# A change to a kernel

A Trainium2 kernel in raw Bass. Each change is traced through the code before it is run; then its result is given, and at the end why.

## The inputs

From the reference program:

~~~python
D_MODEL = 1024
BATCH = 1
SEQ = 1024
DEPTH = 1
HEAD_DIM = 64
QBLK = 128
RMS_EPS = 1e-6
NEG = -1e30
FORCE = 1e30
A_HEADS = 4
A_QK = HEAD_DIM // 2
A_V = HEAD_DIM
B_HEADS = 4
B_KV = 2
B_WINDOW = 128
C_HEADS = 8
C_KV = 2
CMP_LEN = 32
CMP_STRIDE = 16
CMP_HID = 128
SLC_LEN = 64
SLC_TOPN = 8
SLC_QBLK = 64
C_WINDOW = 512
A_W = A_HEADS * A_V
B_W = B_HEADS * HEAD_DIM
C_W = C_HEADS * HEAD_DIM
D_MIX = A_W + B_W + C_W
KV_B = B_KV * HEAD_DIM
KV_C = C_KV * HEAD_DIM
N_GATES = 3 * C_HEADS
SPLIT_SIZES = (A_W, A_W, A_W, A_W, B_W, KV_B, KV_B, B_W, C_W, KV_C, KV_C, KV_C, KV_C, KV_C, KV_C, N_GATES, C_W)
IN_COLS = 4 * A_W + 2 * B_W + 2 * KV_B + 2 * C_W + 6 * KV_C + N_GATES
kernel_name = 'hybrid_diffattn_swa_nsa_parallel_heads'
_drawn_inputs = setup_inputs
def setup_inputs(seed: int = 0) -> dict:
    key = jax.random.key(seed)
    ks = jax.random.split(key, 17)
    f32 = jnp.float32
    nrm = lambda k, shape, sc: jax.random.normal(k, shape, dtype=f32) * sc
    return {
        'x': nrm(ks[0], (BATCH, SEQ, D_MODEL), 1.0),
        'norm_w': 1.0 + nrm(ks[1], (DEPTH, D_MODEL), 0.02),
        'w_in': nrm(ks[2], (DEPTH, D_MODEL, IN_COLS), D_MODEL ** -0.5),
        'w_out': nrm(ks[3], (DEPTH, D_MIX, D_MODEL), D_MIX ** -0.5),
        'diff_lq1': nrm(ks[4], (DEPTH, A_QK), 0.1),
        'diff_lk1': nrm(ks[5], (DEPTH, A_QK), 0.1),
        'diff_lq2': nrm(ks[6], (DEPTH, A_QK), 0.1),
        'diff_lk2': nrm(ks[7], (DEPTH, A_QK), 0.1),
        'diff_subln': 1.0 + nrm(ks[8], (DEPTH, A_V), 0.02),
        'sinks': nrm(ks[9], (DEPTH, B_HEADS), 1.0),
        'cmp_pe_k': nrm(ks[10], (DEPTH, CMP_LEN, HEAD_DIM), 0.1),
        'cmp_pe_v': nrm(ks[11], (DEPTH, CMP_LEN, HEAD_DIM), 0.1),
        'cmp_wk1': nrm(ks[12], (DEPTH, CMP_LEN * HEAD_DIM, CMP_HID), (CMP_LEN * HEAD_DIM) ** -0.5),
        'cmp_wk2': nrm(ks[13], (DEPTH, CMP_HID, HEAD_DIM), CMP_HID ** -0.5),
        'cmp_wv1': nrm(ks[14], (DEPTH, CMP_LEN * HEAD_DIM, CMP_HID), (CMP_LEN * HEAD_DIM) ** -0.5),
        'cmp_wv2': nrm(ks[15], (DEPTH, CMP_HID, HEAD_DIM), CMP_HID ** -0.5),
        'final_norm': 1.0 + nrm(ks[16], (D_MODEL,), 0.02),
    }
def setup_inputs(seed=0):
    import zlib
    import numpy as np
    out = dict(_drawn_inputs(seed))
    spreads = {}
    factors = {'norm_w': 4.959,
     'diff_lq1': 4.69,
     'diff_lk1': 5.856,
     'diff_lq2': 8.0,
     'diff_lk2': 8.0,
     'diff_subln': 8.0,
     'sinks': 8.0,
     'cmp_pe_k': 8.0,
     'cmp_pe_v': 4.816,
     'cmp_wk1': 3.094,
     'cmp_wk2': 3.08,
     'final_norm': 2.86}
    for name, (base, spread) in spreads.items():
        noise = np.random.default_rng([zlib.crc32(name.encode()), seed]).standard_normal(out[name].shape)
        drawn = base * np.exp(spread * noise) if base else spread * noise
        out[name] = jnp.asarray(drawn.astype(out[name].dtype))
    for name, factor in factors.items():
        out[name] = (out[name] * factor).astype(out[name].dtype)
    return out
~~~

## The kernel

This version passes the check below. Parts that the changes do not touch are left out, as marked.

~~~python
from contextlib import ExitStack
import numpy as np
import concourse.bass as bass
from concourse import mybir
F32 = mybir.dt.float32
F32R = mybir.dt.float32r
F16 = mybir.dt.float16
BF16 = mybir.dt.bfloat16
ALU = mybir.AluOpType
ACT = mybir.ActivationFunctionType
AX = mybir.AxisListType
P = 128
D = 1024
S = 1024
KT = D // P
NT = S // P
HD = 64
A_QK = 32
# ... lines 19 to 23 left out
A_H, B_H, C_H, KV = 4, 4, 8, 2
# ... lines 25 to 29 left out
OUT_SLABS = (0, 4, 6, 8)
CW = 640
BW = 256
# ... lines 33 to 44 left out
def projection_phase(nc, x, norm_row, identity, w_val, w_gate, w_feat, gate_dram, ident, hT, xh, xl, wr, wh, wl, v3, glog):
    xin, xs, nw, junk = hT[:, 0:4, :], hT[:, 4:6, :], hT[:, 6, :], hT[:, 7, :]
# ... lines 47 to 50 left out
    NV, NS, W = 3, 3 + 4, 256
    U = 3
    TURNS = TC // U
    with ExitStack() as ctx:
        def sb(name, shape):
            return ctx.enter_context(nc.sbuf_tensor(name, shape, F32))
        def sem(name):
            return ctx.enter_context(nc.semaphore(name))
        ss, rs, ms, nt = sb("x_square_sums", [P, NT]), sb("x_rstd", [P, NT]), sb("x_mean_squares", [P, NT]), sb("x_newton", [P, NT])
        epsc = sb("norm_eps", [P, 1])
        nat = [ctx.enter_context(nc.psum_tensor(f"nat{i}", [P, 512], F32)) for i in range(4)]
        tp = [ctx.enter_context(nc.psum_tensor(f"x_transposed{i}", [P, 512], F32)) for i in range(4)]
        feat = tp + nat[0:2]
        ident_in, nw_in, eps_set = sem("ident_in"), sem("nw_in"), sem("eps_set")
        x_in = [sem(f"x_in{i}") for i in range(XS)]
        squares, roots, inverted, scaled = sem("squares_summed"), sem("roots_taken"), sem("roots_inverted"), sem("x_scaled")
        turned, x_high, x_low = sem("x_turned"), sem("x_high_written"), sem("x_low_written")
        w_in = [sem(f"slab_in{i}") for i in range(2)]
        high, low, done = sem("slab_high"), sem("slab_low"), sem("nat_done")
        v_first, v_rest, v_second, v_third = sem("v_first_part"), sem("v_rest"), sem("v_second_part"), sem("v_third_part")
        glog_copied, g_exp, g_chain, g_ready = sem("gate_logits_copied"), sem("gate_exp"), sem("gate_chain"), sem("gate_ready")
# ... lines 72 to 87 left out
        def _(sp):
# ... lines 89 to 92 left out
            def load_slab(s):
                if s >= 2:
                    sp.wait_ge(low, s - 1)
                src = w_val[s] if s < NV else w_gate[s - NV]
                sp.dma_start(slab(wr, s), src).then_inc(w_in[s % 2], 16)
            def store(s):
                for i in range(NT):
                    n = (s - NV) * NT + i
                    sp.wait_ge(g_ready, n + 1)
                    sp.dma_start(gate_dram[i * P:(i + 1) * P, (s - NV) * W:(s - NV + 1) * W],
                                 sg[:, n % 4, :]).then_inc(g_out[n % 4], 16)
            load_x(0)
            sp.dma_start(nw, norm_row.partition_broadcast(P)).then_inc(nw_in, 16)
            sp.dma_start(ident[:, :], identity).then_inc(ident_in, 16)
            load_x(1)
            load_slab(0)
            load_x(2)
            load_x(3)
            load_slab(1)
            for i in range(XS, NT):
# ... lines 113 to 115 left out
            for s in range(NV, NS):
                store(s)
                if s == NV:
                    for j in range(2):
                        sp.wait_ge(low, NS - 1)
                        sp.dma_start(chunk(wr, j), w_feat[j]).then_inc(f_in[j], 16)
                if s == NV + 1:
                    sp.wait_ge(low, NS)
# ... lines 124 to 131 left out
        def _(act):
# ... lines 133 to 166 left out
            act.wait_ge(eps_set, 1)
# ... lines 168 to 204 left out
        def _(dve):
            steps = Chain(dve, inverted)
            gates = Chain(dve, g_chain)
            def x_low_part(i):
                for h in range(2):
                    dve.wait_ge(x_high, 2 * i + h + 1)
                    nc.vector.tensor_tensor(xl[:, 4 * h:4 * h + 4, i * P:(i + 1) * P], bank(i, h),
                                            xh[:, 4 * h:4 * h + 4, i * P:(i + 1) * P].bitcast(F32),
                                            ALU.subtract).then_inc(x_low, 1)
            def scale_x(i):
# ... lines 215 to 224 left out
                nc.vector.scalar_tensor_tensor(out=xs[:, i % 2, :], in0=xin[:, i % XS, :], scalar=rs[:, i:i + 1],
                                               in1=nw, op0=ALU.mult, op1=ALU.mult).then_inc(scaled, 1)
            def split(s):
                dve.wait_ge(high, s + 1)
                nc.vector.tensor_tensor(slab(wl, s), slab(wr, s), slab(wh, s).bitcast(F32), ALU.subtract).then_inc(low, 1)
            def split_chunk(it, j):
                dve.wait_ge(f_high, U * it + (j + 1))
                nc.vector.tensor_tensor(chunk(wl, j), chunk(wr, j), chunk(wh, j).bitcast(F32),
                                        ALU.subtract).then_inc(f_low, 1)
            def value_rest(n):
# ... lines 235 to 238 left out
                nc.vector.tensor_tensor(by_head(rest[:, n % 2, :], s), by_head(nat[n % 4], s),
                                        v3[:, i, 4 * s:4 * s + heads(s), 0, :], ALU.subtract).then_inc(v_rest, 1)
# ... lines 241 to 248 left out
                    dve.wait_ge(g_out[n % 4], 16 * (m // 4))
                nc.vector.tensor_tensor(sg[:, n % 4, :], nat[n % 4][:, 0:W], e[:, n % 2, :], ALU.mult).then_inc(g_ready, 1)
            def evacuate(it, j):
                dve.wait_ge(f_done, 2 * U * it + (2 * j + 2))
                nc.vector.tensor_copy(hT[:, U * it + j, 512:1024], feat[2 * j + 1][:, :]).then_inc(right, 1)
            nc.vector.memset(epsc[:, :], EPS).then_inc(eps_set, 1)
            dve.wait_ge(nw_in, 16)
            scale_x(0)
            for i in range(NT):
                if i + 1 < NT:
                    scale_x(i + 1)
                x_low_part(i)
                if i == 0:
                    split(0)
# ... lines 263 to 288 left out
        def _(pool):
            for n in range(NV * NT):
# ... lines 291 to 296 left out
                nc.gpsimd.tensor_tensor(vh[:, :, 2, :], r, vh[:, :, 1, :], ALU.subtract).then_inc(v_third, 1)
        @block.tensor
        def _(pe):
            def turn(i):
                pe.wait_ge(scaled, i + 1)
                for h in range(2):
                    if i >= 2:
                        pe.wait_ge(x_low, 2 * i + h - 3)
                    for k in range(4):
                        mm = nc.tensor.transpose(bank(i, h)[:, k, :],
                                                 xs[:, i % 2, (4 * h + k) * P:(4 * h + k + 1) * P], ident[:, :])
# ... lines 308 to 326 left out
            def features(it, j, first):
                pe.wait_ge(f_low, U * it + (j + 1))
                a, b = chunk(wh, j), chunk(wl, j)
                for h, copied in ((0, left), (1, right)):
                    if not first:
                        pe.wait_ge(copied, U * it + (j + 1 - U))
                    cols = slice(512 * h, 512 * h + 512)
                    for k in range(KT):
                        nc.tensor.matmul(feat[2 * j + h][:, :], a[:, k, :], xh[:, k, cols], start=(k == 0), stop=False)
                        nc.tensor.matmul(feat[2 * j + h][:, :], a[:, k, :], xl[:, k, cols], start=False, stop=False)
                        mm = nc.tensor.matmul(feat[2 * j + h][:, :], b[:, k, :], xh[:, k, cols],
                                              start=False, stop=(k == KT - 1))
                    mm.then_inc(f_done, 1)
            pe.wait_ge(ident_in, 16)
            turn(0)
            for i in range(NT):
                if i + 1 < NT:
                    turn(i + 1)
                pe.wait_ge(x_low, 2 * i + 2)
                if i == 0:
                    pe.wait_ge(low, 1)
                natural(i)
            for s in range(1, NS):
                pe.wait_ge(low, s + 1)
# ... lines 351 to 363 left out
    def __init__(self, eng, sem, start=0):
        self.eng, self.sem, self.start, self.n = eng, sem, start, 0
# ... lines 366 to 371 left out
    before = [0]
# ... lines 373 to 375 left out
def transpose_run(pe, nc, dst, src, run, first, ident):
    for j, kt in enumerate(run):
        c = (kt - first) * P
        mm = nc.tensor.transpose(dst[:, j, :], src[:, c:c + P], ident[:, :])
# ... lines 380 to 388 left out
def diff_phase(nc, hT, v3, y, ident, bias_full, lams, lam_size):
    UN = A_H * NT
    tiles = [list(range(QT_ORDER[n % NT] + 1)) for n in range(UN)]
    runs, before = softmax_chunks(tiles)
    LOADS = 4
    PS, GS = 3, 4
    K = 3 * A_QK
    with ExitStack() as ctx:
        def sb(name, shape, dt):
            return ctx.enter_context(nc.sbuf_tensor(name, shape, dt))
        def sem(name):
            return ctx.enter_context(nc.semaphore(name))
        raw = sb("a_raw", [K, 2, S], F32)
        qs = sb("a_queries", [K, 4, S], F32R)
        ks = sb("a_keys", [K, 4, S], F32R)
        bias = sb("a_bias", [P, 2, S], F32)
        pr = sb("a_probs", [P, 2 * PS, S], F32)
        pth = sb("a_probsT_high", [P, GS, 4, P], F16)
        ptl = sb("a_probsT_low", [P, GS, 4, P], F16)
        nmax = sb("a_negated_max", [P, 2 * PS], F32)
        sums = sb("a_sums", [P, 2 * PS], F32)
        lam_in = sb("a_lam_vectors", [P, 4, A_QK], F32)
        lam = sb("a_lam", [P, 8], F32)
        coef = lam[:, 6:8]
        sc = [ctx.enter_context(nc.psum_tensor(f"a_scores{i}", [P, S], F32)) for i in range(2)]
        tp = [ctx.enter_context(nc.psum_tensor(f"a_turned{i}", [P, 4, P], F32)) for i in range(2)]
        ov = [ctx.enter_context(nc.psum_tensor(f"a_out{i}", [P, 512], F32)) for i in range(2)]
        lam_loaded, lam_chain, lam_exp, lam_ready = sem("lam_loaded"), sem("lam_chain"), sem("lam_exp"), sem("lam_ready")
        raw_in = [sem(f"a_raw_in{i}") for i in range(2)]
        bias_in = [sem(f"a_bias_in{i}") for i in range(2)]
        stack_high, q_ready, k_ready = sem("a_stack_high"), sem("a_queries_ready"), sem("a_keys_ready")
        scored, biased, exped = sem("a_scored"), sem("a_biased"), sem("a_exped")
        chain, mixed = sem("a_mix_chain"), sem("a_mixed")
# ... lines 422 to 438 stand in the diff
                if h == 0:
                    for i in range(4):
                        sp.dma_start(lam_in[:, i, :], lams[i:i + 1, :].partition_broadcast(P)).then_inc(lam_loaded, 16)
        @block.scalar
        def _(act):
            def stack(j):
                h, m, kind = j // LOADS, j % LOADS // 2, j % 2
                act.wait_ge(raw_in[j % 2], 48 * (j // 2 + 1))
# ... lines 447 to 453 stand in the diff
                act.wait_ge(biased, 2 * n + m + 1)
                s = 2 * (n % PS) + m
                nc.scalar.activation(pr[:, s, 0:w], pr[:, s, 0:w], ACT.Exp, scale=-1.0, bias=nmax[:, s:s + 1],
                                     accum_out=sums[:, s:s + 1]).then_inc(exped, 1)
            def high_part(n):
                for r, run in enumerate(runs[n]):
# ... lines 460 to 464 left out
                    nc.scalar.activation(pth[:, g % GS, 0:k, :], tp[g % 2][:, 0:k, :], ACT.Copy,
# ... lines 466 to 470 left out
            for j in range(LOADS):
                stack(j)
# ... lines 473 to 476 left out
            for n in range(UN):
                h, pos = n // NT, n % NT
                if n + 1 < UN:
                    exponential(n + 1, 0)
                high_part(n)
                if n + 1 < UN:
                    exponential(n + 1, 1)
                if 1 <= pos <= LOADS and h + 1 < A_H:
                    stack(LOADS * (h + 1) + pos - 1)
# ... lines 486 to 488 left out
        @block.vector
        def _(dve):
            def stack(j):
# ... lines 492 to 498 stand in the diff
                at = score_layout(len(tiles[n]))[0]
                h = n // NT
                if n % NT == 0 and m == 0:
# ... lines 502 to 507 stand in the diff
                                               scale=-1.0, scalar=BIG, op0=ALU.add, op1=ALU.min,
                                               accum_out=nmax[:, s:s + 1]).then_inc(biased, 1)
            def mix(n):
                w = len(tiles[n]) * P
                s = 2 * (n % PS)
# ... lines 513 to 516 left out
                mc.link(nc.vector.tensor_scalar(pr[:, s + 1, 0:w], pr[:, s + 1, 0:w], sums[:, s + 1:s + 2], None, ALU.mult))
                nc.vector.scalar_tensor_tensor(out=pr[:, s, 0:w], in0=pr[:, s, 0:w], scalar=sums[:, s:s + 1],
                                               in1=pr[:, s + 1, 0:w], op0=ALU.mult, op1=ALU.add).then_inc(mixed, 1)
            def low_part(n):
                for r, run in enumerate(runs[n]):
                    g = before[n] + r
                    dve.wait_ge(t_high, g + 1)
                    k = len(run)
                    nc.vector.scalar_tensor_tensor(out=ptl[:, g % GS, 0:k, :], in0=tp[g % 2][:, 0:k, :], scalar=PSCALE,
                                                   in1=pth[:, g % GS, 0:k, :], op0=ALU.mult,
                                                   op1=ALU.subtract).then_inc(t_low, 1)
            for j in range(0, LOADS, 2):
                stack(j)
            lc = Chain(dve, lam_chain)
            dve.wait_ge(lam_loaded, 64)
            for i in range(2):
                lc.link(nc.vector.tensor_tensor_reduce(out=lam_in[:, 2 * i, :], in0=lam_in[:, 2 * i, :],
                                                       in1=lam_in[:, 2 * i + 1, :], scale=1.0, scalar=0.0,
                                                       op0=ALU.mult, op1=ALU.add, accum_out=lam[:, i:i + 1]))
            nc.vector.tensor_copy(lam[:, 4:5], lam[:, 0:1]).then_inc(lam_ready, 1)
            for m in range(2):
                add_bias(0, m)
            dve.wait_ge(lam_exp, 1)
            lc.link(nc.vector.tensor_tensor(lam[:, 4:5], lam[:, 2:3], lam[:, 3:4], ALU.subtract))
# ... lines 541 to 550 left out
            for m in range(2):
                add_bias(1, m)
            for n in range(UN):
                h, pos = n // NT, n % NT
                if n + 2 < UN:
                    add_bias(n + 2, 0)
                low_part(n)
                if n + 1 < UN:
                    mix(n + 1)
                if n + 2 < UN:
                    add_bias(n + 2, 1)
                if pos in range(1, LOADS, 2) and h + 1 < A_H:
                    stack(LOADS * (h + 1) + pos - 1)
        @block.gpsimd
        def _(pool):
            for j in range(1, LOADS * A_H, 2):
# ... lines 567 to 573 stand in the diff
                h, qt = n // NT, QT_ORDER[n % NT]
                if n % NT == 0 and m == 0:
                    pe.wait_ge(q_ready, LOADS // 2 * (h + 1))
                    pe.wait_ge(k_ready, LOADS // 2 * (h + 1))
                if n >= 1:
                    pe.wait_ge(biased, 2 * (n - 1) + m + 1)
                s = 2 * (h % 2) + m
                for at, key, w in score_layout(max(qt + 1, 2))[1]:
                    mm = nc.tensor.matmul(sc[m][:, at:at + w], qs[:, s, qt * P:(qt + 1) * P], ks[:, s, key:key + w],
                                          start=True, stop=True)
                mm.then_inc(scored, 1)
            def turn(n):
                pe.wait_ge(mixed, n + 1)
                for r, run in enumerate(runs[n]):
# ... lines 588 to 590 left out
                    transpose_run(pe, nc, tp[g % 2], pr[:, 2 * (n % PS), :], run, 0, ident).then_inc(turned, 1)
# ... lines 592 to 600 left out
            for n in range(2):
                for m in range(2):
                    scores(n, m)
            for n in range(UN):
                if n + 2 < UN:
                    scores(n + 2, 0)
# ... lines 607 to 609 left out
                if n + 2 < UN:
                    scores(n + 2, 1)
            values(UN - 1)
def swa_compress_phase(nc, hT, v3, y, ident, bias_swa, sinks, w1, w2k, w2v, pe_pairs, kch, kcl, vc3):
    UN = B_H * NT
# ... lines 615 to 621 stand in the diff
    FROM = NT
    with ExitStack() as ctx:
        def sb(name, shape, dt):
            return ctx.enter_context(nc.sbuf_tensor(name, shape, dt))
        def sem(name):
            return ctx.enter_context(nc.semaphore(name))
        raw = sb("b_raw", [P, LOADS, S], F32)
# ... lines 629 to 632 left out
        pr = sb("b_probs", [P, GS, BW], F32)
# ... lines 634 to 640 left out
        sc = [ctx.enter_context(nc.psum_tensor(f"b_scores{i}", [P, 512], F32)) for i in range(SS)]
        tp = [ctx.enter_context(nc.psum_tensor(f"b_turned{i}", [P, 4, P], F32)) for i in range(TS)]
# ... lines 643 to 657 left out
        raw_in = [sem(f"b_raw_in{i}") for i in range(LOADS)]
# ... lines 659 to 664 left out
        def stack_at(n):
            return {2 * i + 1: LOADS + i for i in range(LOADS)}.get(n)
        @block.sync
        def _(sp):
            for j in range(LOADS * KV):
                c, i = j // LOADS, j % LOADS
                if c > 0:
                    sp.wait_ge(stack_ready, i + 1)
                src = hT[0:HD, c + 6, :] if i == 0 else hT[HD * (i - 1):HD * i, c + 4, :]
                for band in range(2):
                    sp.dma_start(raw[HD * band:HD * (band + 1), i, :], src).then_inc(raw_in[i], 16)
                if j == 1:
                    for g in range(KV):
                        sp.dma_start(sink[:, RB * g:RB * (g + 1)], sinks[g].partition_broadcast(P)).then_inc(sink_in, 16)
                        sp.dma_start(bias[:, g, :, :], bias_swa[g]).then_inc(bias_in, 16)
                if j == LOADS - 1:
                    sp.dma_start(pes[:, :, :], pe_pairs).then_inc(pe_in, 16)
                    sp.dma_start(w1s, w1).then_inc(w_in, 16)
            for kv in range(2):
                for g in range(KV):
                    src = hT[HD:P, 8 + g, :] if kv == 0 else hT[HD * g:HD * (g + 1), 14, :]
                    group = (KV + 1) * kv + g
                    sp.dma_start(cc[0:HD, group, :], src).then_inc(cc_in, 16)
                    sp.dma_start(cc[HD:P, group, 0:S - 1], src[:, 1:S]).then_inc(cc_in, 16)
# ... lines 689 to 691 left out
        def _(act):
            def stack(j):
                c, i = j // LOADS, j % LOADS
                act.wait_ge(raw_in[i], 32 * (c + 1))
                if i == 0:
                    nc.scalar.copy(kh[:, c, :], raw[:, i, :]).then_inc(stack_high, 1)
                else:
                    nc.scalar.activation(qs[:, RB * c + i - 1, :], raw[:, i, :], ACT.Copy,
                                         scale=HD ** -0.5).then_inc(stack_high, 1)
            def exponentials(n):
# ... lines 702 to 704 left out
                nc.scalar.activation(pr[:, n % GS, 0:w], pr[:, n % GS, 0:w], ACT.Exp, scale=-1.0,
# ... lines 706 to 709 left out
            def high_part(n):
# ... lines 711 to 714 left out
                nc.scalar.activation(pth[:, n % GS, 0:k, :], tp[n % TS][:, 0:k, :], ACT.Copy,
                                     scale=PSCALE).then_inc(t_high, 1)
            for j in range(LOADS):
                stack(j)
            exponentials(0)
            exponentials(1)
            for n in range(UN):
                if n + 2 < UN:
                    exponentials(n + 2)
                high_part(n)
                if stack_at(n):
                    stack(stack_at(n))
# ... lines 727 to 731 left out
            nc.scalar.activation(kch[:, :, 0:NCMP], kp[:, 0:NC2].rearrange("p (g n) -> p g n", g=KV), ACT.Copy,
# ... lines 733 to 739 left out
        def _(dve):
            ch = Chain(dve, chain)
            def stack(j):
                c, i = j // LOADS, j % LOADS
                dve.wait_ge(stack_high, j + 1)
                if i == 0:
                    nc.vector.tensor_tensor(kl[:, c, :], raw[:, i, :], kh[:, c, :].bitcast(F32),
                                            ALU.subtract).then_inc(stack_ready, 1)
                else:
                    low = qs[HD:P, RB * c + i - 1, :]
                    nc.vector.scalar_tensor_tensor(out=low, in0=raw[HD:P, i, :], scalar=HD ** -0.5, in1=low.bitcast(F32),
                                                   op0=ALU.mult, op1=ALU.subtract).then_inc(stack_ready, 1)
            def add_bias(n):
                w = len(tiles[n]) * P
                h, qt = n // NT, n % NT
                if n >= GS:
                    dve.wait_ge(turned, n + 1 - GS)
                dve.wait_ge(scored, n + 1)
                nc.vector.tensor_tensor_reduce(out=pr[:, n % GS, 0:w], in0=sc[n % SS][:, 0:w],
                                               in1=bias[:, h // RB, h % RB, BW - w:BW],
                                               scale=-1.0, scalar=nsink[:, h:h + 1], op0=ALU.add, op1=ALU.min,
                                               accum_out=nmax[:, h, qt:qt + 1]).then_inc(biased, 1)
            def low_part(n):
                dve.wait_ge(t_high, n + 1)
                k = len(tiles[n])
                nc.vector.scalar_tensor_tensor(out=ptl[:, n % GS, 0:k, :], in0=tp[n % TS][:, 0:k, :], scalar=PSCALE,
                                               in1=pth[:, n % GS, 0:k, :], op0=ALU.mult,
                                               op1=ALU.subtract).then_inc(t_low, 1)
# ... lines 768 to 781 left out
            for j in range(LOADS):
                stack(j)
            dve.wait_ge(sink_in, 16 * KV)
            ch.link(nc.vector.tensor_scalar(nsink[:, :], sink[:, :], -1.0, None, ALU.mult))
# ... lines 786 to 794 stand in the diff
                        nc.vector.tensor_copy(cc[:, KV, 512 * kv:512 * kv + 2 * CPL:2], pes[:, kv, :]).then_inc(placed, 1)
                low_part(n)
                if stack_at(n):
                    stack(stack_at(n))
# ... lines 799 to 811 left out
            ch.link(nc.vector.scalar_tensor_tensor(out=kcl[:, :, 0:NCMP], scalar=HD ** -0.5,
                                                   in0=kp[:, 0:NC2].rearrange("p (g n) -> p g n", g=KV),
                                                   in1=kch[:, :, 0:NCMP].bitcast(F32), op0=ALU.mult, op1=ALU.subtract))
            for g in range(KV):
                dve.wait_ge(first, 2 * g + 2)
                for half in range(2):
                    rows = slice(HD * half, HD * half + NCMP)
                    nc.vector.tensor_tensor(rest[rows, g, :], vp[g][rows, 0, 0:HD], vc3[rows, g, 0, :],
                                            ALU.subtract).then_inc(rested, 1)
# ... lines 821 to 825 left out
            for g in range(KV):
                for half in range(2):
                    rows = slice(HD * half, HD * half + NCMP)
                    dve.wait_ge(second, 2 * g + half + 1)
                    nc.vector.tensor_tensor(vc3[rows, g, 2, :], rest[rows, g, :], vc3[rows, g, 1, :], ALU.subtract)
        @block.tensor
        def _(pe):
            def scores(n):
                h, qt = n // NT, n % NT
                if qt == 0:
                    pe.wait_ge(stack_ready, LOADS * (h // RB) + h % RB + 2)
                if n >= SS:
                    pe.wait_ge(biased, n + 1 - SS)
                q = qs[:, h, qt * P:(qt + 1) * P]
                keys = slice(max(qt - 1, 0) * P, max(qt - 1, 0) * P + BW)
                nc.tensor.matmul(sc[n % SS][:, 0:BW], q, kh[:, h // RB, keys], start=True, stop=False)
                nc.tensor.matmul(sc[n % SS][:, 0:BW], q, kl[:, h // RB, keys], start=False, stop=True).then_inc(scored, 1)
            def turn(n):
                pe.wait_ge(exped, n + 1)
                if n >= TS:
                    pe.wait_ge(t_low, n + 1 - TS)
                transpose_run(pe, nc, tp[n % TS], pr[:, n % GS, :], tiles[n], tiles[n][0], ident).then_inc(turned, 1)
# ... lines 848 to 854 left out
            def compress(at):
                kv, lp = at // CPL, at % CPL
                out = hid[:, kv, :].rearrange("p (g n) -> p g n", g=KV + 1)
                groups = slice(KV * kv, KV * kv + KV + 1)
                mm = nc.tensor.matmul(out, w1s[:, kv, lp, :], cc[:, groups, 2 * lp:2 * lp + 16 * (NCMP - 1) + 1:16],
                                      start=(lp == 0), stop=(lp == CPL - 1))
                if lp == CPL - 1:
# ... lines 862 to 870 stand in the diff
                if n == FROM:
                    pe.wait_ge(w_in, 16)
                    pe.wait_ge(placed, 2)
                    pe.wait_ge(cc_in, 16 * 4 * KV)
                if n >= FROM:
                    for at in range(2 * CPL * (n - FROM) // (UN - FROM), 2 * CPL * (n + 1 - FROM) // (UN - FROM)):
                        compress(at)
            values(UN - 2)
            values(UN - 1)
            pe.wait_ge(w2_in, 32)
            pe.wait_ge(act_ready, 1)
            pe.wait_ge(biased, UN)
            pe.wait_ge(t_low, UN)
# ... lines 884 to 890 left out
def nsa_phase(nc, hT, v3, y, ident, kch, kcl, vc3, glog, bias_full, bias_win, bias_cmp, row_valid, force, blocks,
              w_out, final_row):
    HU = 2 * NT
    UN = C_H * HU
    tiles = []
    for n in range(UN):
        qt = QT_ORDER[n % NT]
        tiles.append(list(range(max(qt - 4, 0), qt + 1)) if n % HU < NT else list(range(qt + 1)))
    runs, before = softmax_chunks(tiles)
    AHEAD = 2
    PS, TS, GS = 4, 3, 6
    PAIRS = NT // 2
    GU = RC * HU
    with ExitStack() as ctx:
        def sb(name, shape, dt):
            return ctx.enter_context(nc.sbuf_tensor(name, shape, dt))
        def sem(name):
            return ctx.enter_context(nc.semaphore(name))
        raw = hT[:, 0:2, :]
# ... lines 910 to 913 left out
        pr = hT[:, 10:10 + PS, :]
# ... lines 915 to 937 left out
        tp = [ctx.enter_context(nc.psum_tensor(f"s_turned{i}", [P, 4, P], F32)) for i in range(TS)]
        ov = [ctx.enter_context(nc.psum_tensor(f"s_out{i}", [P, 512], F32)) for i in range(2)]
        const_in, gate_exp = sem("s_const_in"), sem("s_gate_exp")
        raw_in = [sem(f"s_raw_in{i}") for i in range(2)]
# ... lines 942 to 944 left out
        stack_high, q_ready, k_ready = sem("s_stack_high"), sem("s_queries_ready"), sem("s_keys_ready")
# ... lines 946 to 964 left out
        def _(sp):
            sp.dma_start(valid0[:, :], row_valid).then_inc(const_in, 16)
            def load_stack(j):
                if 2 <= j < C_H + 2:
                    sp.wait_ge(q_ready, j - 1)
                elif j >= C_H + 2:
                    sp.wait_ge(k_ready, j - 1 - C_H)
                if j < C_H:
                    src = hT[HD * (j % 2):HD * (j % 2 + 1), 10 + j // 2, :]
                else:
                    g = (j - C_H) // 2
                    src = hT[0:HD, 8 + g, :] if j % 2 == 0 else hT[HD:P, 6 + g, :]
                for band in range(2):
                    sp.dma_start(raw[HD * band:HD * (band + 1), j % 2, :], src).then_inc(raw_in[j % 2], 16)
# ... lines 979 to 1000 left out
            for h in range(2, C_H):
                load_bias(h)
                if h == RC + 1:
                    sp.wait_ge(k_ready, 4)
                    for s, at in enumerate(OUT_SLABS):
                        sp.dma_start(hT[:, at:at + 2, :].rearrange("p a n -> p (a n)"), w_out[s]).then_inc(w_loaded, 16)
                    sp.dma_start(hT[:, 14, :], final_row.partition_broadcast(P)).then_inc(w_loaded, 16)
            sp.wait_ge(w_loaded, 16 * (len(OUT_SLABS) + 1))
        @block.scalar
        def _(act):
            nc.scalar.activation(gate[:, :, :], glog[:, :, :], ACT.Exp, scale=-1.0).then_inc(gate_exp, 1)
            def stack(j):
                act.wait_ge(raw_in[j % 2], 32 * (j // 2 + 1))
                if j < C_H:
                    nc.scalar.copy(qs[:, j, :], raw[:, j % 2, :]).then_inc(stack_high, 1)
                else:
                    if j >= C_H + 2:
                        act.wait_ge(scored, GU - NT if j % 2 == 0 else GU)
                    nc.scalar.activation(kh[:, j % 2, :], raw[:, j % 2, :], ACT.Copy, scale=HD ** -0.5).then_inc(stack_high, 1)
# ... lines 1020 to 1022 left out
            def c_high_part(h):
# ... lines 1024 to 1026 left out
                nc.scalar.activation(pth[:, h % 2, :, :], tp[h % 2][:, :, :], ACT.Copy, scale=PSCALE).then_inc(c_high, 1)
            def exponentials(n):
# ... lines 1029 to 1031 left out
                nc.scalar.activation(pr[:, n % PS, 0:w], pr[:, n % PS, 0:w], ACT.Exp, scale=-1.0,
                                     bias=nmax[:, hb % 4, qt:qt + 1], accum_out=sums[:, hb % 4, qt:qt + 1]).then_inc(exped, 1)
            def high_part(n):
                for i, run in enumerate(runs[n]):
# ... lines 1036 to 1040 left out
                    nc.scalar.activation(pth[:, g % GS, 0:k, :], tp[g % TS][:, 0:k, :], ACT.Copy,
                                         scale=PSCALE).then_inc(t_high, 1)
            stack(0)
            stack(1)
            stack(2)
            c_exponential(0)
            for h in range(C_H):
                if h + 1 < C_H:
                    c_exponential(h + 1)
                if h + 3 < C_H + 2:
                    stack(h + 3)
# ... lines 1052 to 1058 left out
            for n in range(UN):
                if n + 1 < UN:
                    exponentials(n + 1)
                high_part(n)
                if key_stack_at(n):
                    stack(key_stack_at(n))
        @block.vector
        def _(dve):
# ... lines 1067 to 1069 left out
            def stack(j):
                dve.wait_ge(stack_high, j + 1)
                nc.vector.scalar_tensor_tensor(out=kl[:, j % 2, :], in0=raw[:, j % 2, :], scalar=HD ** -0.5,
                                               in1=kh[:, j % 2, :].bitcast(F32), op0=ALU.mult,
                                               op1=ALU.subtract).then_inc(k_ready, 1)
# ... lines 1075 to 1078 left out
            def shift(h):
# ... lines 1080 to 1087 left out
                nc.vector.tensor_tensor(x, x, over_blocks(cmax[:, h, :]), ALU.subtract).then_inc(c_shifted, 1)
# ... lines 1089 to 1102 left out
            def c_low_part(h):
                dve.wait_ge(c_high, h + 1)
                nc.vector.scalar_tensor_tensor(out=ptl[:, h % 2, :, :], in0=tp[h % 2][:, :, :], scalar=PSCALE,
                                               in1=pth[:, h % 2, :, :], op0=ALU.mult, op1=ALU.subtract).then_inc(c_low, 1)
# ... lines 1107 to 1132 left out
            def add_bias(n):
                w = len(tiles[n]) * P
                at = score_layout(len(tiles[n]))[0]
                h, br, qt = place(n)
                if n % NT == 0:
                    dve.wait_ge((bw_in, bf_in)[br][h % 2], 16 * (h // 2 + 1))
                if n == 0:
                    dve.wait_ge(q_ready, C_H)
                if n >= PS:
                    dve.wait_ge(turned, before[n + 1 - PS])
                dve.wait_ge(scored, n + 1)
                b = bw[:, h % 2, CW - w:CW] if br == 0 else bf[h % 2][:, S - w:S]
                nc.vector.tensor_tensor_reduce(out=pr[:, n % PS, 0:w], in0=sc[n % 2][:, at:at + w], in1=b,
                                               scale=-1.0, scalar=BIG, op0=ALU.add, op1=ALU.min,
                                               accum_out=nmax[:, n // NT % 4, qt:qt + 1]).then_inc(biased, 1)
            def low_part(n):
                for i, run in enumerate(runs[n]):
# ... lines 1150 to 1152 left out
                    nc.vector.scalar_tensor_tensor(out=ptl[:, g % GS, 0:k, :], in0=tp[g % TS][:, 0:k, :], scalar=PSCALE,
                                                   in1=pth[:, g % GS, 0:k, :], op0=ALU.mult,
                                                   op1=ALU.subtract).then_inc(t_low, 1)
# ... lines 1156 to 1171 left out
            for h in range(C_H):
# ... lines 1173 to 1177 left out
                if C_H <= h + 3 < C_H + 2:
                    stack(h + 3)
# ... lines 1180 to 1183 left out
            add_bias(0)
# ... lines 1185 to 1188 left out
            add_bias(1)
            dve.wait_ge(c_summed, C_H)
            for n in range(UN):
                if n + AHEAD < UN:
                    add_bias(n + AHEAD)
                low_part(n)
                if key_stack_at(n):
                    stack(key_stack_at(n))
                if n % NT == 2 and n > NT:
                    write_out(n // NT - 1)
            write_out(UN // NT - 1)
        @block.gpsimd
        def _(pool):
            for j in range(C_H):
                pool.wait_ge(stack_high, j + 1)
                low = qs[HD:P, j, :]
                nc.gpsimd.tensor_tensor(low, raw[HD:P, j % 2, :], low.bitcast(F32), ALU.subtract).then_inc(q_ready, 1)
            pool.wait_ge(c_summed, C_H)
            for hb in range(UN // NT):
# ... lines 1208 to 1213 left out
        def _(pe):
# ... lines 1215 to 1225 left out
            def c_turn(h):
# ... lines 1227 to 1229 left out
                for p in range(PAIRS):
                    mm = nc.tensor.transpose(tp[h % 2][:, p, :], cp[:, h % 2, P * p:P * (p + 1)], ident[:, :])
# ... lines 1232 to 1243 left out
            def scores(n):
                h, br, qt = place(n)
                c = h // RC
                if n % GU in (0, NT):
                    pe.wait_ge(k_ready, 2 * c + br + 1)
                if n < 2:
                    pe.wait_ge(c_shifted, C_H)
                else:
                    pe.wait_ge(biased, n - 1)
                if n == NT:
                    pe.wait_ge(mask_ready, 2)
                q = qs[:, h, qt * P:(qt + 1) * P]
                first = tiles[n][0]
                masked = br == 1 and qt >= SEL_T
                for at, key, w in score_layout(max(len(tiles[n]), 2))[1]:
                    keys = slice(first * P + key, first * P + key + w)
                    out = sc[n % 2][:, at:at + w]
                    nc.tensor.matmul(out, q, kh[:, br, keys], start=True, stop=False)
                    mm = nc.tensor.matmul(out, q, kl[:, br, keys], start=False, stop=not masked)
                    if masked:
                        rows = slice(32 * (qt - SEL_T), 32 * (qt - SEL_T + 1))
                        mm = nc.tensor.matmul(out, unselT[rows, c, :], blk[rows, keys], start=False, stop=True)
                mm.then_inc(scored, 1)
            def turn(n):
                pe.wait_ge(exped, n + 1)
                for i, run in enumerate(runs[n]):
                    g = before[n] + i
                    if g >= TS:
                        pe.wait_ge(t_low, g + 1 - TS)
                    transpose_run(pe, nc, tp[g % TS], pr[:, n % PS, :], run, tiles[n][0], ident).then_inc(turned, 1)
# ... lines 1274 to 1292 left out
            scores(0)
            c_values(C_H - 1)
            pe.wait_ge(chosen, KV)
            for g in range(KV):
                mm = nc.tensor.transpose(tp[0][:, g, :], unsel[:, g, :, :].rearrange("p t j -> p (t j)"), ident[:, :])
# ... lines 1298 to 1300 left out
            scores(1)
            for n in range(UN):
                if n + AHEAD < UN:
                    scores(n + AHEAD)
# ... lines 1305 to 1307 left out
            values(UN - 2)
            values(UN - 1)
def out_phase(nc, x, gate_dram, subln, out, hT, y, ident, lam_size):
    AW = A_H * HD
    SLABS, W = 4, D // 4
    GS, XS = 2, 4
    with ExitStack() as ctx:
        def sb(name, shape, dt):
            return ctx.enter_context(nc.sbuf_tensor(name, shape, dt))
        def sem(name):
            return ctx.enter_context(nc.semaphore(name))
        raw = [hT[:, at:at + 2, :].rearrange("p a n -> p (a n)").rearrange("p (k n) -> p k n", k=KT) for at in OUT_SLABS]
# ... lines 1320 to 1338 left out
        turned, high, low = sem("o_turned"), sem("o_high"), sem("o_low")
# ... lines 1340 to 1343 left out
        def _(sp):
# ... lines 1345 to 1352 left out
            sp.dma_start(sub[:, :], subln.partition_broadcast(P)).then_inc(row_in, 16)
# ... lines 1354 to 1367 left out
        def _(act):
# ... lines 1369 to 1386 left out
            for s in range(SLABS):
                nc.scalar.copy(wh[:, :, s * W:(s + 1) * W], raw[s]).then_inc(w_high, 1)
# ... lines 1389 to 1400 left out
        def _(dve):
# ... lines 1402 to 1422 left out
            def low_part(i):
                for h in range(2):
                    dve.wait_ge(high, 2 * i + h + 1)
                    ks = slice(4 * h, 4 * h + 4)
                    nc.vector.tensor_tensor(yl[:, i % 2, ks, :], tp[h][:, :, :], yh[:, i % 2, ks, :].bitcast(F32),
                                            ALU.subtract).then_inc(low, 1)
# ... lines 1429 to 1443 left out
            for s in range(SLABS):
                dve.wait_ge(w_high, s + 1)
                cols = slice(s * W, (s + 1) * W)
                nc.vector.tensor_tensor(wl[:, :, cols], raw[s], wh[:, :, cols].bitcast(F32), ALU.subtract).then_inc(w_low, 1)
# ... lines 1448 to 1462 left out
        def _(pe):
            def turn(i):
                pe.wait_ge(gated, i + 1)
                for h in range(2):
                    if i >= 1:
                        pe.wait_ge(low, 2 * i + h - 1)
                    for k in range(4):
                        mm = nc.tensor.transpose(tp[h][:, k, :], y[:, i, (4 * h + k) * P:(4 * h + k + 1) * P], ident[:, :])
                    mm.then_inc(turned, 1)
            def project(i, halves):
                pe.wait_ge(low, 2 * i + 2)
# ... lines 1474 to 1494 left out
def decoder_trunk(nc, x, norm_row, w_feat, w_val, w_gate, w_out, lams, subln, sinks, pe_pairs, cmp_w1, cmp_w2k,
                  cmp_w2v, final_row, identity, bias_full, bias_win, bias_swa, bias_cmp, row_valid, force, blocks, out):
    gate_dram = nc.dram_tensor("silu_gates", (S, D), F32, kind="Internal").ap()
    with ExitStack() as ctx:
        def sb(name, shape, dt):
            return ctx.enter_context(nc.sbuf_tensor(name, shape, dt))
        ident = sb("identity", [P, P], F32)
# ... lines 1502 to 1507 left out
        with ExitStack() as attention:
            v3 = attention.enter_context(nc.sbuf_tensor("values", [P, NT, VH, 3, HD], BF16))
            with ExitStack() as projection:
# ... lines 1511 to 1517 left out
                projection_phase(nc, x, norm_row, identity, w_val, w_gate, w_feat, gate_dram, ident, hT, xh, xl,
                                 wr, wh, wl, v3, glog)
            y = attention.enter_context(nc.sbuf_tensor("branches", [P, NT, D], F32))
            diff_phase(nc, hT, v3, y, ident, bias_full, lams, lam_size)
            swa_compress_phase(nc, hT, v3, y, ident, bias_swa, sinks, cmp_w1, cmp_w2k, cmp_w2v, pe_pairs, kch, kcl, vc3)
            nsa_phase(nc, hT, v3, y, ident, kch, kcl, vc3, glog, bias_full, bias_win, bias_cmp, row_valid, force, blocks,
                      w_out, final_row)
            out_phase(nc, x, gate_dram, subln, out, hT, y, ident, lam_size)
# ... lines 1526 to 1537 left out
def _constants():
# ... lines 1539 to 1546 left out
    full = np.stack([bias(s, d, d >= 0) for s in slopes8])
    d = q + (CW - P) - np.arange(CW)[None]
    win = np.stack([bias(s, d, (d >= 0) & (d < 512)) for s in slopes8])
    d = q + (BW - P) - np.arange(BW)[None]
    swa = np.stack([bias(s, d, (d >= 0) & (d < 128)) for s in slopes4]).reshape(KV, 2, P, BW).transpose(0, 2, 1, 3)
    block = np.arange(HD)[None, None]
    d = t - (16 * block + 31)
    cmp = np.stack([bias(s, d, (d >= 0) & (block < NCMP)) for s in slopes8]).reshape(C_H, P, NT * HD)
# ... lines 1555 to 1562 left out
    return {"identity": np.eye(P, dtype=f32), "bias_full": full, "bias_win": win, "bias_swa": swa, "bias_cmp": cmp,
# ... lines 1564 to 1567 left out
def kernel(x, norm_w, w_in, w_out, diff_lq1, diff_lk1, diff_lq2, diff_lk2, diff_subln, sinks, cmp_pe_k, cmp_pe_v,
# ... lines 1569 to 1574 left out
    arrays = {
        "x": x[0], "norm_row": norm_w,
        "w_feat": np.stack([_slab(w, c) for c in feat]),
        "w_val": np.stack([_slab(w, c) for c in val]),
        "w_gate": np.stack([_slab(w, c) for c in gate]),
        "w_out": np.stack([_slab(w_out[0][:, 256 * s:256 * s + 256], None).reshape(P, -1) for s in range(4)]),
        "lams": np.concatenate([diff_lq1, diff_lk1, diff_lq2, diff_lk2]),
        "subln": diff_subln, "sinks": sinks.reshape(KV, 1, B_H // KV),
        "pe_pairs": np.stack([cmp_pe_k[0].reshape(CPL, P).T, cmp_pe_v[0].reshape(CPL, P).T], axis=1),
        "cmp_w1": np.stack([pairs(cmp_wk1[0]), pairs(cmp_wv1[0])], axis=1),
# ... lines 1585 to 1595 left out
~~~

## The check

Each version is built for the chip and then run in the instruction-level simulator with its race detector on. The run must end, and the outputs must be finite and agree with the reference within bounds. A version can fail by a data race, a semaphore race, a deadlock, NaN or inf, wrong values, a read of memory that it has not written, or a refusal by the build. The simulator fills memory that was never written with NaN and refuses most reads of bytes that still belong to an earlier tile.

## Change 1, to the kernel above

~~~diff
--- before.py
+++ after.py
@@ -422,17 +422,19 @@
         turned, t_high, t_low = sem("a_turned"), sem("a_turned_high"), sem("a_turned_low")
         valued, copied = sem("a_valued"), sem("a_copied")
         block = ctx.enter_context(nc.Block())
+        def raw_of(j):
+            return pr[0:K, 2 * PS - 4 + j, :] if j in (2, 3) else raw[:, j % 2, :]
         @block.sync
         def _(sp):
             for h in range(A_H):
                 for m in range(2):
                     for kind in range(2):
                         j = LOADS * h + 2 * m + kind
-                        if j >= 2:
+                        if j >= 4:
                             sp.wait_ge((q_ready, k_ready)[kind], j // 2)
                         src = hT[HD * (h % 2) + A_QK * m:HD * (h % 2) + A_QK * (m + 1), h // 2 + 2 * kind, :]
                         for band in range(3):
-                            sp.dma_start(raw[A_QK * band:A_QK * (band + 1), j % 2, :], src).then_inc(raw_in[j % 2], 16)
+                            sp.dma_start(raw_of(j)[A_QK * band:A_QK * (band + 1), :], src).then_inc(raw_in[j % 2], 16)
                 if h >= 2:
                     sp.wait_ge(biased, 2 * NT * (h - 1))
                 sp.dma_start(bias[:, h % 2, :], bias_full[2 * h + 1]).then_inc(bias_in[h % 2], 16)
@@ -447,7 +449,7 @@
                 if h >= 2:
                     act.wait_ge(scored, 2 * NT * (h - 1))
                 dst = (qs, ks)[kind]
-                nc.scalar.activation(dst[:, 2 * (h % 2) + m, :], raw[:, j % 2, :], ACT.Copy,
+                nc.scalar.activation(dst[:, 2 * (h % 2) + m, :], raw_of(j), ACT.Copy,
                                      scale=A_QK ** -0.5 if kind == 0 else 1.0).then_inc(stack_high, 1)
             def exponential(n, m):
                 w = len(tiles[n]) * P
@@ -492,7 +494,7 @@
                 h, m = j // LOADS, j % LOADS // 2
                 dve.wait_ge(stack_high, j + 1)
                 low = qs[A_QK:2 * A_QK, 2 * (h % 2) + m, :]
-                nc.vector.scalar_tensor_tensor(out=low, in0=raw[A_QK:2 * A_QK, j % 2, :], scalar=A_QK ** -0.5,
+                nc.vector.scalar_tensor_tensor(out=low, in0=raw_of(j)[A_QK:2 * A_QK, :], scalar=A_QK ** -0.5,
                                                in1=low.bitcast(F32), op0=ALU.mult, op1=ALU.subtract).then_inc(q_ready, 1)
             def add_bias(n, m):
                 w = len(tiles[n]) * P
@@ -502,6 +504,8 @@
                     dve.wait_ge(bias_in[h % 2], 16 * (h // 2 + 1))
                 if n >= PS and m == 0:
                     dve.wait_ge(turned, before[n + 1 - PS])
+                if n == PS - 1:
+                    dve.wait_ge(k_ready, LOADS // 2)
                 dve.wait_ge(scored, 2 * n + m + 1)
                 s = 2 * (n % PS) + m
                 nc.vector.tensor_tensor_reduce(out=pr[:, s, 0:w], in0=sc[m][:, at:at + w], in1=bias[:, h % 2, S - w:S],
@@ -567,7 +571,7 @@
                 h, m = j // LOADS, j % LOADS // 2
                 pool.wait_ge(stack_high, j + 1)
                 low = ks[2 * A_QK:K, 2 * (h % 2) + m, :]
-                nc.gpsimd.tensor_tensor(low, raw[2 * A_QK:K, j % 2, :], low.bitcast(F32), ALU.subtract).then_inc(k_ready, 1)
+                nc.gpsimd.tensor_tensor(low, raw_of(j)[2 * A_QK:K, :], low.bitcast(F32), ALU.subtract).then_inc(k_ready, 1)
         @block.tensor
         def _(pe):
             def scores(n, m):
@@ -615,7 +619,7 @@
     RB = B_H // KV
     tiles = [list(range(max(n % NT - 1, 0), n % NT + 1)) for n in range(UN)]
     LOADS = 1 + RB
-    SS, TS, GS = 2, 3, 4
+    SS, TS, GS = 3, 2, 4
     NC2 = KV * NCMP
     DATA = (slice(0, NC2), slice(NCMP, NCMP + NC2))
     PE_AT = (NC2, 32)
@@ -786,9 +790,10 @@
             dve.wait_ge(bias_in, 16 * KV)
             add_bias(0)
             add_bias(1)
+            add_bias(2)
             for n in range(UN):
-                if n + 2 < UN:
-                    add_bias(n + 2)
+                if n + 3 < UN:
+                    add_bias(n + 3)
                 if n == FROM - 2:
                     dve.wait_ge(pe_in, 16)
                     for kv in range(2):
@@ -862,9 +867,10 @@
                     mm.then_inc(hidden, 1)
             scores(0)
             scores(1)
+            scores(2)
             for n in range(UN):
-                if n + 2 < UN:
-                    scores(n + 2)
+                if n + 3 < UN:
+                    scores(n + 3)
                 turn(n)
                 if n >= 2:
                     values(n - 2)
~~~

### Trace

1. The diff, in order.
 - `diff_phase`: new `raw_of(j)` sends loads 2 and 3 to `pr[0:K, 4, :]` and `pr[0:K, 5, :]` (PS = 3, so `2 * PS - 4 + j` is 4 and 5). Other loads stay in `raw[:, j % 2, :]`.
 - The sync queue waits on `q_ready`/`k_ready` only from j >= 4, formerly j >= 2. The DMA destination becomes `raw_of(j)`; the semaphore stays `raw_in[j % 2]`.
 - ACT `stack`, DVE `stack` and Pool read `raw_of(j)`.
 - DVE `add_bias` gains a wait on `k_ready` >= 2 at n == 2.
 - `swa_compress_phase`: SS 2 to 3, TS 3 to 2, touching the `sc` and `tp` banks.
 - DVE and PE run `add_bias` and `scores` three units ahead instead of two.

2. Shapes and bounds of `raw_of`. K = 96. `pr` is `[P, 6, S]`, so slots 4 and 5 exist, and `pr[0:K, 4, :]` is [96, 1024], like `raw[:, 0, :]`. Bands slice 0:32, 32:64 and 64:96. The DVE operand starts at partition 32 in both inputs, and the Pool operand at 64 in both. Both memories are SBUF F32 as before, so the operands are legal.

3. Reuse of the staging slots of `raw`. Is slot 0 overwritten early? Load 4 goes to `raw[:, 0, :]`, last used by load 0. It waits for `q_ready` >= 2. DVE raises `q_ready` once for j = 0 and once for j = 2, each after `stack_high`, so ACT and DVE have both read load 0. Load 5 waits for `k_ready` >= 2, which is Pool after j = 1 and 3. Load 6 waits for `q_ready` >= 3, which covers load 4. The last, load 15, waits for `k_ready` >= 7, which covers j = 13. Data in the slots is not overwritten.

4. The lent slots of `pr`. The first writer of slots 4 and 5 as scores is `add_bias(2, m)` (s = 2 * 2 + m). DVE issues `stack(0)` and `stack(2)` before it, and its own reading of slot 4 is known complete by then: `stack(2)` raises `q_ready`, PE waits for `q_ready` >= 2 before `scores(0, 0)`, and DVE waits for `scored` in `add_bias`; `stack(2)` itself waited for `stack_high` >= 3. Slot 5 is read by ACT in `stack(3)` and by Pool for j = 3. The added `dve.wait_ge(k_ready, LOADS // 2)` needs both Pool operations, and the j = 3 one waited for `stack_high` >= 4. All readers are covered. The wait cannot block, because ACT runs `stack(0)` to `stack(3)` before its unit loop, and neither DVE nor PE has to progress for Pool's j = 1 and 3.

5. The arrival semaphores. Three DMAs fill each load, each with `.then_inc(raw_in[j % 2], 16)`. ACT waits `act.wait_ge(raw_in[j % 2], 48 * (j // 2 + 1))`: 48 for j = 0, 96 for j = 2, 48 for j = 1, 96 for j = 3. Question: which increments can bring `raw_in[0]` to 48?
 Before the change, load 2 was issued only after `q_ready` >= 1. That needs DVE `stack(0)`, hence ACT `stack(0)`, hence the wait for 48 already passed. At most three DMAs could then be outstanding on `raw_in[0]`, and 48 meant all three.
 After the change, `if j >= 4:` skips j = 2. The sync queue issues loads 0, 1, 2 and 3 with no wait among them: twelve DMAs, of which six raise `raw_in[0]` and six raise `raw_in[1]`. The total that can be reached on `raw_in[0]` with no progress by ACT is 96.

6. Does same-queue issue order rescue the wait for 48? The Trainium skill's page "DMA: Bandwidth & Descriptors" says completion is not FIFO per issuing engine, and that two in-flight DMAs sharing a semaphore can satisfy a wait before the earlier one has fully landed. So 48 can be made of bands 0 and 1 of load 0 plus band 0 of load 2, or of partial counts from all six. ACT then runs `nc.scalar.activation(dst..., raw_of(0), ...)` with band 2 of `raw[:, 0, :]` still in flight. No other wait stands in front of `stack(0)` in the printed `h >= 2` test. The suspicion holds for `raw_in[0]`, and identically for j = 1 against j = 3 on `raw_in[1]`.

7. Later loads on those semaphores. Load 4 is issued after `q_ready` >= 2, so ACT has passed 96, and the six earlier DMAs are complete when it starts. Its target is 144, with three DMAs outstanding. From j = 4 on, each semaphore has one load in flight. The ambiguity is confined to the first four loads, and these are issued on every run.

8. `swa` banks. `sc` and `tp` are each 2 KiB tiles: 3 + 2 equals the former 2 + 3. Lines 643 to 657, which may alias these banks by index, are left out, so nothing is concluded from them.

9. `swa` slots run by hand. PE `scores(n)` for n >= 3 waits for `biased` >= n - 2: `scores(3)` needs `add_bias(0)`, the previous user of `sc[0]`. A middle trip, n = 10 in the loop, issues `scores(13)`, needing `biased` >= 11, that is unit 10 in bank 1; 13 % 3 is also 1. The last is `scores(31)`, needing 29, unit 28, bank 1 both times. For `tp`, `turn(2)` waits for `t_low` >= 1, and DVE's low part waits for `t_high`, so ACT and DVE have both read `tp[0]`. For `pr`, `add_bias(n)` waits for `turned` >= n - 3, four slots deep: `add_bias(4)` needs unit 0 turned.

10. Can `swa` deadlock with the longer lead? DVE iteration n = 1 runs `add_bias(4)`, needing `turned` >= 1 and `scored` >= 5. PE trip 0 runs `scores(3)` (`biased` >= 1, given) and `turn(0)` (`exped` >= 1, from ACT). Trip 1 runs `scores(4)` with `biased` >= 2, also given. At n = 2, `turn(2)` needs `low_part(0)`, which DVE does right after `add_bias(3)`. No cycle appears in the printed lines. Head 2 starts with `scores(16)` in PE trip 13, needing `stack_ready` >= 5, supplied after DVE trip 3. The `placed` copies occur in DVE trip 6, before PE trip 8 asks for them.

11. Weighing. The `pr` lending and the `swa` lead are closed by printed waits. The fault is the dropped wait for j = 2 and 3 with `raw_in` still only two semaphores: the waits for 48 on both can be met by increments of a different load. It is met at the very start of `diff_phase`, and arises from issue structure rather than from a rare schedule. A stale read of `raw` would be its consequence, so a data-race report is the second possibility. The forecast is a semaphore race on `raw_in`.

Verdict before the run: it fails with a semaphore race (chance of passing: 5 in 100).

### Result

The version failed with a semaphore race.

~~~text
SemaphoreRace: Activation (I-3060) waits for semaphore $143 a_raw_in0 >= 48, which can be met by SP (I-2987) (incremented it to 16), SP (I-2988) (incremented it to 32), SP (I-2989) (incremented it to 48) and also by SP (I-2988) (incremented it to 32), SP (I-2989) (incremented it to 48), SP (I-2993) (incremented it to 64): on hardware the wait may pass after either.
~~~

## Trying a fix

Steps 5 and 6 found it: I-2987 to I-2989 are load 0's bands, and I-2993 is load 2's, which can replace I-2987 in the 48. `a_raw_in1` has the same slip with loads 1 and 3. Each of four early loads needs its own semaphore.

~~~diff
--- before.py
+++ after.py
@@ -415,5 +415,5 @@
         ov = [ctx.enter_context(nc.psum_tensor(f"a_out{i}", [P, 512], F32)) for i in range(2)]
         lam_loaded, lam_chain, lam_exp, lam_ready = sem("lam_loaded"), sem("lam_chain"), sem("lam_exp"), sem("lam_ready")
-        raw_in = [sem(f"a_raw_in{i}") for i in range(2)]
+        raw_in = [sem(f"a_raw_in{i}") for i in range(LOADS)]
         bias_in = [sem(f"a_bias_in{i}") for i in range(2)]
         stack_high, q_ready, k_ready = sem("a_stack_high"), sem("a_queries_ready"), sem("a_keys_ready")
@@ -435,5 +435,5 @@
                         src = hT[HD * (h % 2) + A_QK * m:HD * (h % 2) + A_QK * (m + 1), h // 2 + 2 * kind, :]
                         for band in range(3):
-                            sp.dma_start(raw_of(j)[A_QK * band:A_QK * (band + 1), :], src).then_inc(raw_in[j % 2], 16)
+                            sp.dma_start(raw_of(j)[A_QK * band:A_QK * (band + 1), :], src).then_inc(raw_in[j % LOADS], 16)
                 if h >= 2:
                     sp.wait_ge(biased, 2 * NT * (h - 1))
@@ -446,5 +446,5 @@
             def stack(j):
                 h, m, kind = j // LOADS, j % LOADS // 2, j % 2
-                act.wait_ge(raw_in[j % 2], 48 * (j // 2 + 1))
+                act.wait_ge(raw_in[j % LOADS], 48 * (j // LOADS + 1))
                 if h >= 2:
                     act.wait_ge(scored, 2 * NT * (h - 1))
~~~

Loads j and j + 4 now share a semaphore, and the sync queue's wait for `j // 2` puts load j + 4 after the reads of load j. Each target of 48 per round therefore counts one load, and the early issue stays. Two more semaphores are taken. The `swa` lead has not yet run past this fault, and its left-out lines are the main remaining risk; the printed waits there hold, so a pass is likely. Chance of passing: 87 in 100.

The patched version stopped with an error in the simulator.

~~~text
RuntimeError: Attempt to update semaphore #138 o_stored2 but uncleared and last updated by feat_right_copied
~~~

### A second try, on top of the first

The first try's cause stands, as the message no longer names `a_raw_in0`; its patch fell short by taking two more semaphores. Number 138 goes to `o_stored2` of the last phase while it still holds what `feat_right_copied` of another phase left in it. The numbers fit: `a_raw_in0` was 143 with four semaphores made before it in `diff_phase`, so 139 was the first there. The two extra ones likely used up the fresh numbers; the allocation itself is not printed. A repair must therefore keep two semaphores. Twelve early DMAs put exactly 96 on each, and load 4 or 5 is issued only after `stack(2)` or `stack(3)` has passed its wait. Waiting for 96 before any of the first four stacks counts every early band and leaves nothing to be exchanged.

~~~diff
--- before.py
+++ after.py
@@ -415,5 +415,5 @@
         ov = [ctx.enter_context(nc.psum_tensor(f"a_out{i}", [P, 512], F32)) for i in range(2)]
         lam_loaded, lam_chain, lam_exp, lam_ready = sem("lam_loaded"), sem("lam_chain"), sem("lam_exp"), sem("lam_ready")
-        raw_in = [sem(f"a_raw_in{i}") for i in range(LOADS)]
+        raw_in = [sem(f"a_raw_in{i}") for i in range(2)]
         bias_in = [sem(f"a_bias_in{i}") for i in range(2)]
         stack_high, q_ready, k_ready = sem("a_stack_high"), sem("a_queries_ready"), sem("a_keys_ready")
@@ -435,5 +435,5 @@
                         src = hT[HD * (h % 2) + A_QK * m:HD * (h % 2) + A_QK * (m + 1), h // 2 + 2 * kind, :]
                         for band in range(3):
-                            sp.dma_start(raw_of(j)[A_QK * band:A_QK * (band + 1), :], src).then_inc(raw_in[j % LOADS], 16)
+                            sp.dma_start(raw_of(j)[A_QK * band:A_QK * (band + 1), :], src).then_inc(raw_in[j % 2], 16)
                 if h >= 2:
                     sp.wait_ge(biased, 2 * NT * (h - 1))
@@ -446,5 +446,5 @@
             def stack(j):
                 h, m, kind = j // LOADS, j % LOADS // 2, j % 2
-                act.wait_ge(raw_in[j % LOADS], 48 * (j // LOADS + 1))
+                act.wait_ge(raw_in[j % 2], 48 * max(j // 2 + 1, 2))
                 if h >= 2:
                     act.wait_ge(scored, 2 * NT * (h - 1))
~~~

The semaphore count is that of the passing kernel again, so `o_stored2` should get a clean number. The targets are 96 for loads 0 to 3, then 144 and upward with one load in flight on each semaphore. The sync queue issues the first four loads with no wait, so 96 is always reached and no deadlock follows. A fault in the left-out lines of `swa_compress_phase` stays possible, though the last run reached `out_phase`. Chance of passing: 91 in 100.

The patched version passed the check.

The run confirms that waiting for 96 clears the race and that two semaphores leave `o_stored2` usable; it was not run on a chip. The patch cures the fault. It gives up an overlap: `stack(0)` also waits for load 2, `stack(1)` for load 3. How numbers run out was a guess at left-out lines. "A repair must therefore keep two semaphores" is too strong: the run shows only that four failed. The first try's "Each of four early loads needs its own semaphore" is too strong as well: two pass once the wait demands all 96.

## Why change 1 failed

In the passing kernel `if j >= 2:` protected the wait for 48: load 2 waited for `q_ready` >= 1, which follows ACT's `stack(0)`.

The deciding rule comes from the message and from the Trainium skill's DMA page: completion is not FIFO per issuing engine, and in-flight DMAs that share a semaphore can satisfy a wait early. That page records stale reads on trn2, so a chip could read stale bands here too; this kernel was not run on one.

The first try met a second rule: the simulator refuses to update a semaphore that still holds another one's count.

The trace in hindsight. The forecast was right, and steps 5 and 6 decided it. The message reports `a_raw_in0`; the twin on `raw_in[1]` in step 6 follows from the same lines, though no run shows it. The patched version treats both alike. Its pass also agrees, in the simulator, with steps 4, 9 and 10 on the lent `pr` slots and the `swa` lead, since the patch leaves those lines alone. Step 8 left the bank aliases in left-out lines open; the pass shows no fault there.

To carry over. When a change drops a wait that spaced DMA loads on one semaphore, check that every increment which a remaining wait does not count is ordered after that wait or after the increments that it counts, or else that the wait demands the whole sum in flight. Before adding semaphores for this, check that the kernel can spare them.
